# A change to a kernel

A Trainium2 kernel in raw Bass for eight cores. Each change is traced through the code before it is run; then its result is given, and at the end why.

## The inputs

From the reference program:

~~~python
D_MODEL = 1024
BATCH = 1
SEQ = 1024
DEPTH = 1
N_META = 16
HEAD_DIM = 64
CONV_WIDTH = D_MODEL // 4
CONV_HEADS = CONV_WIDTH // HEAD_DIM
CONV_K = 3
POOL_WIDTH = D_MODEL // 4
POOL_WINDOWS = (2, 4, 8, 16)
N_POOL_GROUPS = len(POOL_WINDOWS)
PG = POOL_WIDTH // N_POOL_GROUPS
ATTN_WIDTH = D_MODEL // 2
ATTN_HEADS = ATTN_WIDTH // HEAD_DIM
MIX_WIDTH = CONV_WIDTH + POOL_WIDTH + ATTN_WIDTH
IN_WIDTH = 3 * CONV_WIDTH + POOL_WIDTH + 3 * ATTN_WIDTH
D_FF = 4 * D_MODEL
Q_BLOCK = 128
EPS = 1e-6
SPLITS = (CONV_WIDTH, 2 * CONV_WIDTH, 3 * CONV_WIDTH,
          3 * CONV_WIDTH + POOL_WIDTH,
          3 * CONV_WIDTH + POOL_WIDTH + ATTN_WIDTH,
          3 * CONV_WIDTH + POOL_WIDTH + 2 * ATTN_WIDTH)
kernel_name = "hybrid_conv_pool_stickbreak_trunk"
_drawn_inputs = setup_inputs
def setup_inputs(seed: int = 0) -> dict:
    key = jax.random.key(seed)
    ks = jax.random.split(key, 12)
    f32 = jnp.float32
    nrm = lambda k, s: jax.random.normal(k, s, f32)
    return {
        "x": nrm(ks[0], (BATCH, SEQ, D_MODEL)),
        "meta_tokens": nrm(ks[1], (N_META, D_MODEL)),
        "g_mix": 1.0 + 0.02 * nrm(ks[2], (DEPTH, D_MODEL)),
        "w_in": nrm(ks[3], (DEPTH, D_MODEL, IN_WIDTH)) * D_MODEL ** -0.5,
        "w_conv": nrm(ks[4], (DEPTH, CONV_K, CONV_WIDTH)) * CONV_K ** -0.5,
        "w_pool": nrm(ks[5], (DEPTH, N_POOL_GROUPS, PG, PG)) * PG ** -0.5,
        "pool_scale": 1.0 + 0.02 * nrm(ks[6], (DEPTH, POOL_WIDTH)),
        "w_out": nrm(ks[7], (DEPTH, MIX_WIDTH, D_MODEL)) * MIX_WIDTH ** -0.5,
        "g_mlp": 1.0 + 0.02 * nrm(ks[8], (DEPTH, D_MODEL)),
        "w_up": nrm(ks[9], (DEPTH, D_MODEL, D_FF)) * D_MODEL ** -0.5,
        "w_down": nrm(ks[10], (DEPTH, D_FF, D_MODEL)) * D_FF ** -0.5,
        "g_final": 1.0 + 0.02 * nrm(ks[11], (D_MODEL,)),
    }
def setup_inputs(seed=0):
    import zlib
    import numpy as np
    out = dict(_drawn_inputs(seed))
    spreads = {}
    factors = {'meta_tokens': 2.744,
     'g_mix': 2.988,
     'pool_scale': 31.506,
     'g_mlp': 13.403,
     'g_final': 7.973}
    for name, (base, spread) in spreads.items():
        noise = np.random.default_rng([zlib.crc32(name.encode()), seed]).standard_normal(out[name].shape)
        drawn = base * np.exp(spread * noise) if base else spread * noise
        out[name] = __import__('jax').numpy.asarray(drawn.astype(out[name].dtype))
    for name, factor in factors.items():
        out[name] = (out[name] * factor).astype(out[name].dtype)
    return out
~~~

## The kernel

This version passes the check below. Parts that the changes do not touch are left out, as marked.

~~~python
from contextlib import ExitStack
import concourse.bass as bass
from concourse import mybir
F32 = mybir.dt.float32
F32R = mybir.dt.float32r
BF16 = mybir.dt.bfloat16
ALU = mybir.AluOpType
AXIS = mybir.AxisListType
ACT = mybir.ActivationFunctionType
P = 128
BANK = 512
EPS = 1e-6
CORES = 8
D, SEQ, N_META, D_FF = 1024, 1024, 16, 4096
HD, CONV, POOL, ATTN = 64, 256, 256, 512
WINDOWS = (2, 4, 8, 16)
MASKED = -float(2 ** 40)
KT = D // P
LP = N_META + SEQ
NB = SEQ // P
OWN = P // NB
HALO = 2 * OWN
PAIRS = ATTN // P
PW = 2 * P
Z_BANKS = (2, 3, 4, 7)
Z_RING = len(Z_BANKS)
Y_BANK = 5
OUT_BANKS = (6, 1)
UP_BANKS = (0, 7, 2)
TURN_BANKS = (3, 4)
H_BANKS = (3, 2, 4, 5)
SUM_BANKS = (5, 6)
V_CHUNKS = 4
Q_AT = V_CHUNKS
POOL_AT = Q_AT + PAIRS
K_AT = POOL_AT + 2
CONV_UNITS = [("cc", 0), ("cx", 0), ("cb", 0), ("cc", 1), ("cx", 1), ("cb", 1)]
CONV_AT = K_AT + PAIRS
OUT_AT = CONV_AT + len(CONV_UNITS)
DEEP_AT = OUT_AT + 3
MLP_AT = OUT_AT + KT
FG = D_FF // BANK
MLP = [("up", f, j) for j0 in (0, 2) for f in (0, 1) for j in (j0, j0 + 1)] + [("up", 2, j) for j in range(4)]
for _f in range(3, FG):
    MLP += [("down", _f - 3, j) for j in range(4)] + [("up", _f, j) for j in range(4)]
MLP += [("down", _f, j) for _f in range(FG - 3, FG) for j in range(4)]
CHUNKS = MLP_AT + len(MLP)
CW = 1024
WHOLE_KEYS = 3
K_SPLIT = N_META + P * WHOLE_KEYS
Q_WHOLE = PW - 2 * OWN * WHOLE_KEYS
HEAD_X = 272
HEAD_G = BANK + HEAD_X
HEAD_W = HEAD_G + D // P
ROW_RING = 4
ROW_OWN, ROW_META, ROWS = NB, NB + 1, NB + 2
G_MIX, G_MLP, SCALE, TAPS, NVEC = 0, 8, 16, 18, 24
def chunk_of(kind, f, j):
    return MLP_AT + MLP.index((kind, f, j))
def trunk(nc, head_in, xt, x_rows, vecs, w_pool, g_final, w_all, out):
    cursor = [-(-nc.sbuf_base // 64) * 64]
    def region(size):
        start = cursor[0]
        cursor[0] += -(-size // 32) * 32
        return start
    def at(name, shape, dt, offset):
        return nc.alloc_sbuf_tensor_at(name, shape, dt, offset=offset)
    XT = region(2 * KT * LP * 4)
    VR = region((NB + 1) * ATTN * 4)
    KR = region(2 * PAIRS * LP * 4)
    QR = region(2 * PAIRS * PW * 4)
    AR = region(2 * V_CHUNKS * CW * 4)
    RB = region(LP * 4)
    KF = region(2 * K_SPLIT * 4)
    RING = region(3 * 2 * CW * 4)
    RAW = region(4 * CW * 4)
    HI_LO = 2 * CW * 4
    RING_B = 3
    RING_C = 7
    FEAT = XT + RING_C * HI_LO
# ... lines 81 to 86 left out
    KHALF = 2 * LP * 4
    x_pack = at("x_pack", [P, 2, KT, P], F32R, KR + 2 * KHALF)
    META_LO = 32
# ... lines 90 to 95 left out
    Q_AT_END = KR + 3 * KHALF + 2 * K_SPLIT * 4 + (LP - K_SPLIT) * 4
# ... lines 97 to 119 left out
    mt_hi = at("mt_hi", [P, 2, BANK], F32R, o + 16384)
    mt_lo = at("mt_lo", [P, 2, BANK], F32R, o + 20480)
    g_final_b = at("g_final_b", [P, D], F32, o + 24576)
    o_sum = at("o_sum", [P, D], F32, o + 28672)
    h = at("h", [P, D], F32, VR)
    junk = at("junk", [P, D], F32, VR + 4096)
    o_buf = at("o_buf", [P, D], F32, VR + 8192)
    o_gain = at("o_gain", [P, D], F32, VR + 12288)
# ... lines 128 to 147 left out
    EXTRA = region(3 * CW * 4)
# ... lines 149 to 151 left out
    RING_DEEP = len(ring_deep)
    def const(name, shape, dt):
        n = 1
        for s in shape[1:]:
            n *= s
        return at(name, shape, dt, region(n * (2 if dt == BF16 else 4)))
# ... lines 158 to 168 left out
    stats = const("stats", [P, 16], F32)
    assert cursor[0] <= nc.sbuf_usable_end, (cursor[0], nc.sbuf_usable_end)
    H_SPLITS = range(MLP_AT, MLP_AT + 6)
    RAW_AT = DEEP_AT + 1
    RAW_RING = (11, 12, 13, 14, 0, 1, 2, 3)
    RAW_DEEP = (4, 5, 6, 11, 12, 13, 14, 0, 1, 2, 7, 8, 9, 10, 3)
    def raw_slot(n):
        if n < POOL_AT:
            return n % 4
        return RAW_RING[(n - POOL_AT) % len(RAW_RING)] if n < RAW_AT else RAW_DEEP[(n - RAW_AT) % len(RAW_DEEP)]
    def raw_before(n):
        return max((i for i in range(n) if raw_slot(i) == raw_slot(n)), default=None)
    def loaded(n):
        return 16 * sum(raw_slot(i) == raw_slot(n) for i in range(n + 1))
    def parts(n):
        if n < V_CHUNKS:
            return tuple(w[:, 2 * n:2 * n + 2, :].rearrange("p k n -> p (k n)") for w in (wv_hi, wv_lo))
        hi, lo = ring_b[n % RING_B] if n < DEEP_AT else ring_deep[(n - DEEP_AT) % RING_DEEP]
        return hi[:], lo[:]
    K_CUTS = [(0, K_SPLIT), (K_SPLIT, 320), (K_SPLIT + 320, 320)]
    ROW_CUTS = [(5, N_META, BANK), (6, N_META + BANK, BANK), (7, 0, N_META)]
    K_UNITS = [("k", p, c) for p in range(PAIRS) for c in range(3)]
    UNITS = [("pool", 0), ("pool", 1)] + K_UNITS[:2] + [("map", 0)] + K_UNITS[2:] + CONV_UNITS
    UNIT_ATTN = UNITS.index(("k", 2, 0))
    UNIT_CONV = UNITS.index(("cc", 0))
    X_PARTS = [(0, 0, HEAD_X), (0, HEAD_X, 256), (0, HEAD_X + 256, LP - HEAD_X - 256)] + [(1, 0, LP - BANK), (1, LP - BANK, BANK)]
    X_PARTS += [(k, 0, LP) for k in range(2, KT)]
    FIRST = sum(k == 0 for k, _, _ in X_PARTS)
    WARM_STEPS = 10
    def value_raw(k):
        return head[:, 0:ATTN] if k == 0 else raw[k // 2][:, (k % 2) * ATTN:(k % 2 + 1) * ATTN]
    def x_part(i):
        k, c0, w = X_PARTS[i]
        return head[:, ATTN:ATTN + w] if i == 0 else x_raw[:, k, c0:c0 + w]
    def x_gain(k):
        return head[:, HEAD_G + k:HEAD_G + k + 1]
    TILES = [(7, 6, 5), (4,), (3,), (2,), (1,), (0,), (-1,)]
    NT = len(TILES)
    SLOTS = 2 * NT
    WHOLE_FROM = NT
    def first(b):
        return max(b, 0)
    def width(b):
        return PW - 2 * OWN * first(b)
    def rows(b):
        return P if b >= 0 else N_META
    def keys(b):
        return slice(N_META + P * b, N_META + P * (b + 1)) if b >= 0 else slice(0, N_META)
    def offset(t, b):
        return sum(2 * width(i) for i in TILES[t % NT] if i > b)
    def cols(t):
        return sum(2 * width(i) for i in TILES[t % NT])
    def trows(t):
        return rows(TILES[t % NT][-1])
    def piece(view, t, b, a):
        o = offset(t, b) + a * width(b)
        return view[0:rows(b), o:o + width(b)]
    def both(view, t, b):
        o = offset(t, b)
        return view[0:rows(b), o:o + 2 * width(b)].rearrange("p (a n) -> p a n", a=2)
    STEPS = [(u, k) for u in range(UNIT_ATTN, len(UNITS)) for k in range(KT)]
    SHARES = {-1: 12, 0: 12, 1: 12, 2: 12, 3: 8, 4: 8, 5: 8, 6: 8, 7: 8, 8: 8}
    OUT_SLOTS = {0: 10, 1: 11, 2: 12, 3: 13}
    def steps_in(s):
        begin = sum(n for i, n in SHARES.items() if i < s)
        return STEPS[begin:begin + SHARES.get(s, 0)]
    def units_in(s):
        return [u for u, k in steps_in(s) if k == KT - 1]
    def out_in(s):
        return [k for k, i in OUT_SLOTS.items() if i == s]
    def chunk_unit(u):
        kind, i = UNITS[u][:2]
        return {"pool": POOL_AT, "k": K_AT}[kind] + i if kind in ("pool", "k") else CONV_AT + u - UNIT_CONV
    def halved(u):
        return UNITS[u][0] == "k" and UNITS[u][2] == 0
    def k_rank(u):
        return sum(halved(i) for i in range(u))
    def last_unit(n):
        return max(u for u in range(len(UNITS)) if UNITS[u][0] != "map" and chunk_unit(u) == n)
    def splits_after(u):
        return [n for n in range(POOL_AT + RING_B, DEEP_AT) if last_unit(n - RING_B) == u]
    EARLY_SPLITS = {11: (0, 1), 12: (2, 3), 13: (4,)}
    def splits_in(s):
        return ([n for u in units_in(s - 1) for n in splits_after(u)] + [DEEP_AT + i for i in EARLY_SPLITS.get(s, ())])
    SPLITS = list(range(Q_AT, POOL_AT + RING_B)) + [n for u in range(UNIT_ATTN) for n in splits_after(u)]
    SPLITS += [n for s in range(SLOTS) for n in splits_in(s)] + list(range(H_SPLITS[0], CHUNKS))
    assert sorted(SPLITS) == list(range(Q_AT, CHUNKS))
    def split_rank(n):
        return SPLITS.index(n) + 1
    def quarter(i):
        return slice((i % 2) * PW, (i % 2 + 1) * PW)
    AHEAD = 4
    LAST_TURN = chunk_of("up", FG - 1, 3) + AHEAD + 4
    UP_END = {chunk_of("up", f, 3): f for f in range(FG)}
    with ExitStack() as ctx:
        psum = ctx.enter_context(nc.psum_tensor("psum", [P, 8, BANK], F32))
        def sem(name):
            return ctx.enter_context(nc.semaphore(name))
# ... lines 267 to 273 left out
        hi_done, lo_done, out_used, mlp_used = sem("hi_done"), sem("lo_done"), sem("out_used"), sem("mlp_used")
# ... lines 275 to 279 left out
        v_ready, v_saved = sem("v_ready"), sem("v_saved")
        q_part, q_saved, q_turned, q_hi_made, q_lo_made, q_tail_made = (
            sem("q_part"), sem("q_saved"), sem("q_turned"), sem("q_hi_made"), sem("q_lo_made"), sem("q_tail_made"))
        proj_ready, proj_free, k_hi_made, k_lo_made = sem("proj_ready"), sem("proj_free"), sem("k_hi_made"), sem("k_lo_made")
        pooled_made, mixed_split = sem("pooled_made"), sem("mixed_split")
        z_ready, abs_made, exp_made, ln_made, sp_made, sp_split = (
            sem("z_ready"), sem("abs_made"), sem("exp_made"), sem("ln_made"), sem("sp_made"), sem("sp_split"))
        later_zero, later_added, sp_hi_made = sem("later_zero"), sem("later_added"), sem("sp_hi_made")
        l_hi_made, l_lo_made = sem("l_hi_made"), sem("l_lo_made")
        s_ready, a_made, a_used = sem("s_ready"), sem("a_made"), sem("a_used")
        y_hi_made, y_lo_made = sem("y_hi_made"), sem("y_lo_made")
        part_ready, h_added, h_turned, hf_made, ht_hi_made, ht_lo_made = (
            sem("part_ready"), sem("h_added"), sem("h_turned"), sem("hf_made"), sem("ht_hi_made"), sem("ht_lo_made"))
        up_ready, relu_made, m_squared, m_turned, mt_hi_made, mt_lo_made = (
            sem("up_ready"), sem("relu_made"), sem("m_squared"), sem("m_turned"), sem("mt_hi_made"), sem("mt_lo_made"))
        ss2_made, sum_ready, o_summed, ms3_made, sd3_made, r3_made, gained, stored = (
            sem("ss2_made"), sem("sum_ready"), sem("o_summed"), sem("ms3_made"), sem("sd3_made"), sem("r3_made"),
            sem("gained"), sem("stored"))
        o_made = [sem("o_made0"), sem("o_made1")]
        def used(n):
            if n < POOL_AT:
                return q_part, n - Q_AT + 1
            if n < OUT_AT:
                return proj_ready, last_unit(n) + 1
            if n < MLP_AT - 2:
                return out_used, n - OUT_AT + 1
            if n < MLP_AT:
                return part_ready, 2
            kind, f, j = MLP[n - MLP_AT]
            if kind == "up" and j == 3:
                return up_ready, f + 1
            return mlp_used, sum(MLP[i][0] == "down" or MLP[i][2] < 3 for i in range(n - MLP_AT + 1))
        block = ctx.enter_context(nc.Block())
        @block.sync
        def _(sp_eng):
            def load_chunk(n):
                before = raw_before(n)
                if before is not None and before < V_CHUNKS:
                    sp_eng.wait_ge(wv_lo_done, 2 * before + 2)
                elif before is not None:
                    sp_eng.wait_ge(lo_done, split_rank(before))
                elif raw_slot(n) == 14:
                    sp_eng.wait_ge(v_ready, NB + 1)
                elif 4 <= raw_slot(n) < 11:
                    sp_eng.wait_ge(z_ready, NT if raw_slot(n) < 7 else SLOTS)
                sp_eng.dma_start(raw[raw_slot(n)][:], w_all[n]).then_inc(raw_loaded[raw_slot(n)], 16)
            def load_x(i):
                k, c0, w = X_PARTS[i]
                sp_eng.dma_start(x_raw[:, k, c0:c0 + w], xt[:, k, c0:c0 + w]).then_inc(x_loaded[i], 16)
            def load_row(i):
                if i >= ROW_RING:
                    sp_eng.wait_ge(sq_made, i - ROW_RING + 1)
                n = N_META if i == ROW_META else P
                sp_eng.dma_start(row[i % ROW_RING][0:n, :], x_rows[i, 0:n, :]).then_inc(row_loaded[i % ROW_RING], 16)
            sp_eng.dma_start(head[:], head_in).then_inc(head_loaded, 16)
            for i in range(1, FIRST):
                load_x(i)
            sp_eng.dma_start(raw[0][:, ATTN:CW], w_all[0, :, ATTN:CW]).then_inc(raw_loaded[0], 16)
            sp_eng.wait_ge(head_loaded, 16)
            load_x(FIRST)
            load_x(FIRST + 1)
            sp_eng.wait_ge(x_loaded[FIRST - 1], 16)
            for j in range(1, V_CHUNKS):
                load_chunk(j)
                if j == 1:
                    sp_eng.wait_ge(x_loaded[FIRST + 1], 16)
                load_x(FIRST + 2 * j)
                load_x(FIRST + 2 * j + 1)
            sp_eng.dma_start(vec[:], vecs).then_inc(vec_loaded, 16)
            sp_eng.wait_ge(consts_made, 1)
            for g in range(len(WINDOWS)):
                r = (g % 2) * HD
                sp_eng.dma_start(pool_w[r:r + HD, g // 2, r:r + HD], w_pool[g]).then_inc(map_loaded, 16)
            for i in range(ROW_RING):
                load_row(i)
            for n in range(Q_AT, CHUNKS):
                load_chunk(n)
                if n == Q_AT:
                    for i in range(ROW_RING, ROWS):
                        load_row(i)
                if n == MLP_AT - 1:
                    sp_eng.wait_ge(proj_free, len(UNITS))
                    sp_eng.dma_start(x_tok[:], x_rows[ROW_OWN]).then_inc(x_tok_loaded, 16)
                if n == MLP_AT + 24:
                    sp_eng.wait_ge(y_lo_made, 4)
                    sp_eng.dma_start(g_final_b[:], g_final.partition_broadcast(P)).then_inc(g_final_loaded, 16)
            for n in range(2):
                sp_eng.wait_ge(o_made[n], 1)
                sp_eng.dma_start(out[:, n * BANK:(n + 1) * BANK], o_buf[:, n * BANK:(n + 1) * BANK]).then_inc(stored, 16)
            sp_eng.wait_ge(stored, 32)
        @block.gpsimd
        def _(pool):
            steps = [0]
            def link(ins):
                steps[0] += 1
                ins.then_inc(pool_step, 1)
                pool.wait_ge(pool_step, steps[0])
            nc.gpsimd.memset(pool_w[:], 0.0).then_inc(consts_made, 1)
            link(nc.gpsimd.memset(ones[:], 1.0))
            for eye in (ident, ident_bf):
                link(nc.gpsimd.memset(eye[:], 0.0))
                nc.gpsimd.affine_select(out=eye[:], in_=eye[:], compare_op=ALU.not_equal, fill=1.0, base=0,
                                        pattern=[[-1, P]], channel_multiplier=1).then_inc(consts_made, 1)
            link(nc.gpsimd.memset(mask_bf[:], 0.0))
            for j in range(4):
                nc.gpsimd.affine_select(out=mask_bf[:, j, :], in_=mask_bf[:, j, :], compare_op=ALU.is_gt, fill=MASKED,
                                        base=P - OWN, pattern=[[1, OWN]], channel_multiplier=-1).then_inc(consts_made, 1)
            link(nc.gpsimd.memset(neg_f[:], -1.0))
# ... lines 388 to 390 left out
            for q in (q_hi, q_lo):
                nc.gpsimd.memset(q[:].bitcast(F32), 0.0).then_inc(consts_made, 1)
            pool.wait_ge(x_lo_done, len(X_PARTS))
            nc.gpsimd.memset(q_tail[:], 0.0).then_inc(consts_made, 1)
            def split_k(u):
                _, p, c = UNITS[u]
                c0, w = K_CUTS[c]
                pool.wait_ge(k_hi_made, k_rank(u) + 1)
                nc.gpsimd.tensor_tensor(k_hl[p][:, 1, c0:c0 + w], kf[:, k_rank(u) % 2, 0:w], k_hl[p][:, 0, c0:c0 + w].bitcast(F32),
                                        ALU.subtract).then_inc(k_lo_made, 1)
# ... lines 401 to 441 left out
        def _(act):
            def split_hi(n):
                act.wait_ge(raw_loaded[raw_slot(n)], loaded(n))
                if n >= DEEP_AT + RING_C:
                    act.wait_ge(*used(n - RING_DEEP))
                elif n >= DEEP_AT:
                    act.wait_ge(proj_ready, len(UNITS))
                elif n >= Q_AT + RING_B:
                    act.wait_ge(*used(n - RING_B))
                nc.scalar.activation(parts(n)[0], raw[raw_slot(n)][:], ACT.Copy).then_inc(hi_done, 1)
            def square(i):
                n = N_META if i == ROW_META else P
                col = 0 if i == ROW_META else i + 1
                act.wait_ge(row_loaded[i % ROW_RING], 16 * (i // ROW_RING + 1))
                act.wait_ge(sq_zero, 1)
                v = row[i % ROW_RING][0:n, :]
                nc.scalar.activation(v, v, ACT.Square, accum_out=r_tok[0:n, col:col + 1]).then_inc(sq_made, 1)
            nc.scalar.preload_act_table_set("sqrt_and_others")
            for k in range(KT):
                if k == 1 or k and k % 2 == 0:
                    act.wait_ge(raw_loaded[raw_slot(k // 2)], loaded(k // 2))
                if k >= 1:
                    nc.scalar.activation(wv_hi[:, k, :], value_raw(k), ACT.Copy).then_inc(wv_hi_done, 1)
                for i, (kk, c0, w) in enumerate(X_PARTS):
                    if kk != k:
                        continue
                    act.wait_ge(head_loaded if i == 0 else x_loaded[i], 16)
                    nc.scalar.activation(xt_hl[:, 0, k, c0:c0 + w], x_part(i), ACT.Copy, scale=x_gain(k)).then_inc(x_hi_done, 1)
            for i in range(ROW_RING):
                square(i)
# ... lines 472 to 474 left out
            act.wait_ge(ms_ready, 1)
            nc.scalar.activation(r_tok[:], r_tok[:], ACT.Sqrt).then_inc(sd_ready, 1)
            split_hi(5)
            act.wait_ge(x_lo_done, len(X_PARTS))
            split_hi(6)
            act.wait_ge(r_tok_made, 1)
            act.wait_ge(sq_made, ROWS)
            def save_v(b, n):
                act.wait_ge(v_ready, n + 1)
                nc.scalar.activation(v_all[:, b + 1, :], psum[:, b, :], ACT.Copy, scale=r_tok[:, b + 1:b + 2]).then_inc(v_saved, 1)
            for b in range(NB):
                save_v(b, b)
# ... lines 487 to 494 left out
            nc.scalar.activation(q_tok[:], psum[:, 3, :], ACT.Copy,
                                 scale=r_tok[:, NB + 1:NB + 2]).then_inc(q_saved, 1)
            split_hi(POOL_AT + 2)
            def k_high(u):
                _, p, c = UNITS[u]
                c0, w = K_CUTS[c]
                act.wait_ge(proj_free, u + 1)
                nc.scalar.activation(k_hl[p][:, 0, c0:c0 + w], kf[:, k_rank(u) % 2, 0:w], ACT.Copy).then_inc(k_hi_made, 1)
            def queries_hi():
                act.wait_ge(q_turned, 1)
                act.wait_ge(consts_made, 11)
                for j in range(2):
                    r = slice(HD * j, HD * (j + 1))
                    nc.scalar.activation(q_tail[r, :, :].rearrange("p a (b t) -> p a b t", t=2 * OWN)[..., j * OWN:(j + 1) * OWN],
                                         psum[r, 4, :].rearrange("p (a b t) -> p a b t", a=PAIRS, b=NB)[:, :, WHOLE_KEYS:, :],
                                         ACT.Copy, scale=HD ** -0.5).then_inc(q_tail_made, 1)
                    nc.scalar.activation(q_hi[r, :, :].rearrange("p a (b t) -> p (a b) t", b=NB)[:, :, j * OWN:(j + 1) * OWN],
                                         psum[r, 4, :].rearrange("p (b t) -> p b t", t=OWN), ACT.Copy,
                                         scale=HD ** -0.5).then_inc(q_hi_made, 1)
            for u in range(UNIT_ATTN):
                for n in splits_after(u):
# ... lines 516 to 524 left out
            def soft(t):
# ... lines 526 to 535 left out
                act.wait_ge(abs_made, t + 1)
                nc.scalar.activation(v, v, ACT.Exp, scale=-1.0).then_inc(exp_made, 1)
                act.wait_ge(exp_made, t + 1)
                nc.scalar.activation(v, v, ACT.Ln, bias=1.0).then_inc(ln_made, 1)
            def weights(t):
                act.wait_ge(s_ready, t + 1)
                if t >= 2:
                    act.wait_ge(a_used, t - 1)
                r, w = trows(t), cols(t)
                src, dst = psum[0:r, Z_BANKS[t % Z_RING], 0:w], a_buf[0:r, t % 2, 0:w]
                nc.scalar.activation(dst, src, ACT.Exp).then_inc(a_made, 1)
            def features_hi(g):
                act.wait_ge(a_used, NT * (g + 1))
                if g == 0:
                    act.wait_ge(z_ready, NT)
                else:
                    act.wait_ge(proj_ready, len(UNITS))
                for j in range(2):
                    r = slice(HD * j, HD * (j + 1))
                    dst = feat_attn[g][r, 0].rearrange("p a (b t) -> p (a b) t", b=NB)
                    src = psum[r, Y_BANK, :].rearrange("p (b t) -> p b t", t=2 * OWN)[:, :, j * OWN:(j + 1) * OWN]
                    nc.scalar.activation(dst, src, ACT.Copy).then_inc(y_hi_made, 1)
            soft(0)
            soft(1)
# ... lines 560 to 571 left out
            def turned_hi(i):
                act.wait_ge(hf_made, i + 1)
                nc.scalar.activation(ht_hi[:, 2 * i:2 * i + 2, :].rearrange("p k t -> p (k t)"), hf[:, i // 2, quarter(i)],
                                     ACT.Copy).then_inc(ht_hi_made, 1)
            def mt_high(f):
                act.wait_ge(m_turned, f + 1)
                if f >= 2:
                    act.wait_ge(*used(chunk_of("down", f - 2, 3)))
                nc.scalar.activation(mt_hi[:, f % 2, :], psum[:, TURN_BANKS[f % 2], :], ACT.Copy).then_inc(mt_hi_made, 1)
            for n in H_SPLITS[:4]:
                split_hi(n)
# ... lines 583 to 588 left out
            for n in range(H_SPLITS[-1] + 1, CHUNKS):
                split_hi(n)
                if n == DEEP_AT + RING_C + 8:
                    act.wait_ge(h_added, 4)
                    nc.scalar.activation(junk[:], h[:], ACT.Square, accum_out=stats[:, 0:1]).then_inc(ss2_made, 1)
                f = UP_END.get(n - AHEAD)
                if f is not None:
                    act.wait_ge(up_ready, f + 1)
                    if f >= 2:
                        act.wait_ge(m_turned, f - 1)
                    nc.scalar.activation(m_buf[:, f % 2, :], psum[:, UP_BANKS[f % 3], :], ACT.Relu).then_inc(relu_made, 1)
                    act.wait_ge(relu_made, f + 1)
                    nc.scalar.activation(m_buf[:, f % 2, :], m_buf[:, f % 2, :], ACT.Square).then_inc(m_squared, 1)
                    if f >= 1:
                        mt_high(f - 1)
                if n == LAST_TURN:
                    mt_high(FG - 1)
            nc.scalar.preload_act_table_set("sqrt_and_others")
            for n in range(2):
                act.wait_ge(o_summed, n + 1)
                act.wait_ge(ss2_made, n + 1)
                nc.scalar.activation(junk[:, n * BANK:(n + 1) * BANK], o_sum[:, n * BANK:(n + 1) * BANK], ACT.Square,
                                     accum_out=stats[:, 4 + n:5 + n]).then_inc(ss2_made, 1)
            act.wait_ge(ms3_made, 1)
            act.wait_ge(ss2_made, 3)
            nc.scalar.activation(stats[:, 7:8], stats[:, 5:6], ACT.Sqrt, bias=stats[:, 6:7], scale=1.0 / D).then_inc(sd3_made, 1)
            act.wait_ge(r3_made, 1)
            act.wait_ge(gained, 2)
            nc.scalar.activation(o_buf[:, BANK:D], o_gain[:, BANK:D], ACT.Copy, scale=stats[:, 8:9]).then_inc(o_made[1], 1)
        @block.vector
        def _(dve):
            steps = [0]
            def link(ins):
                steps[0] += 1
                ins.then_inc(dve_step, 1)
                dve.wait_ge(dve_step, steps[0])
            def split_lo(n):
                hi, lo = parts(n)
                dve.wait_ge(hi_done, split_rank(n))
                nc.vector.tensor_tensor(lo, raw[raw_slot(n)][:], hi.bitcast(F32), ALU.subtract).then_inc(lo_done, 1)
            nc.vector.memset(r_tok[:], 0.0).then_inc(sq_zero, 1)
            nc.vector.memset(zeros_bf[:], 0.0).then_inc(zeros_made, 1)
            dve.wait_ge(head_loaded, 16)
            nc.vector.tensor_copy(wv_hi[:, 0, :], value_raw(0)).then_inc(wv_first_made, 1)
            for k in range(KT):
                if k == 0:
                    dve.wait_ge(wv_first_made, 1)
# ... lines 636 to 638 left out
                for i, (kk, c0, w) in enumerate(X_PARTS):
# ... lines 640 to 642 left out
                    nc.vector.scalar_tensor_tensor(xt_hl[:, 1, k, c0:c0 + w], x_part(i), x_gain(k), xt_hl[:, 0, k, c0:c0 + w].bitcast(F32),
                                                   ALU.mult, ALU.subtract).then_inc(x_lo_done, 1)
            dve.wait_ge(consts_made, 2)
            nc.vector.tensor_scalar(neg_one[:], ones[:], -1.0, None, ALU.mult).then_inc(tri_made, 1)
            nc.vector.tensor_copy(ones_r[:], ones[:])
            dve.wait_ge(x_lo_done, len(X_PARTS))
            for x in range(2):
                src = xt_hl[:, x, :, N_META:LP].rearrange("p k (b t) -> p k b t", t=P)[..., P - OWN:P]
# ... lines 651 to 657 left out
            def own(n):
                return r_row[:, N_META:LP].rearrange("p (b t) -> p b t", t=P)[:, :, P - n:P]
            def unit_psum(u, n):
                return psum[:, u % 2, 0:NB * n].rearrange("p (b t) -> p b t", b=NB)
            split_lo(Q_AT)
            dve.wait_ge(sq_made, ROWS)
            nc.vector.tensor_scalar(r_tok[:], r_tok[:], 1.0 / D, EPS, ALU.mult, ALU.add).then_inc(ms_ready, 1)
            dve.wait_ge(sd_ready, 1)
            nc.vector.reciprocal(r_tok[:], r_tok[:]).then_inc(r_tok_made, 1)
            dve.wait_ge(r_tok_made, 1)
            link(nc.vector.tensor_copy(r_tok_hi[:], r_tok[:, 0:NB + 1]))
            link(nc.vector.tensor_tensor(r_tok_lo[:], r_tok[:, 0:NB + 1], r_tok_hi[:].bitcast(F32), ALU.subtract))
            for r, d in ((r_tok_hi, diag_hi), (r_tok_lo, diag_lo)):
                nc.vector.tensor_tensor(d[:, N_META:LP].rearrange("p (b t) -> p b t", t=P),
                                        r[:, 1:NB + 1].bitcast(F32).unsqueeze(2).broadcast_to([P, NB, P]),
                                        ident[:].unsqueeze(1).broadcast_to([P, NB, P]), ALU.mult).then_inc(diag_made, 1)
                nc.vector.tensor_scalar(d[0:N_META, 0:N_META], ident[0:N_META, 0:N_META], r[0:N_META, 0:1].bitcast(F32), None,
                                        ALU.mult).then_inc(diag_made, 1)
            for n in (Q_AT + 1, Q_AT + 2):
                split_lo(n)
            dve.wait_ge(v_meta_made, 1)
            nc.vector.tensor_tensor(v_meta[0:N_META, :], v_meta[0:N_META, :], psum[0:N_META, 2, :], ALU.add).then_inc(v_meta_made, 1)
            split_lo(Q_AT + 3)
            split_lo(POOL_AT)
            for i, (bank, c0, w) in enumerate(ROW_CUTS):
                dve.wait_ge(row_ready, 1)
                nc.vector.tensor_copy(r_row[:, c0:c0 + w], psum[:, bank, 0:w]).then_inc(r_ready, 1)
            for n in range(POOL_AT + 1, POOL_AT + RING_B):
                split_lo(n)
            dve.wait_ge(r_ready, len(ROW_CUTS))
            def save_k(u):
                _, p, c = UNITS[u]
                c0, w = K_CUTS[c]
                dve.wait_ge(proj_ready, u + 1)
                if halved(u):
                    if k_rank(u) >= 2:
                        dve.wait_ge(k_lo_made, k_rank(u) - 1)
                    dst = kf[:, k_rank(u) % 2, 0:w]
                else:
                    dst = k_tail[p][:, c0 - K_SPLIT:c0 - K_SPLIT + w]
                nc.vector.tensor_tensor(dst, psum[:, u % 2, 0:w], r_row[:, c0:c0 + w], ALU.mult).then_inc(proj_free, 1)
            def queries_lo():
                for j in range(2):
                    r = slice(HD * j, HD * (j + 1))
                    hi, lo = (q[r, :, :].rearrange("p a (b t) -> p (a b) t", b=NB)[:, :, j * OWN:(j + 1) * OWN]
                              for q in (q_hi, q_lo))
                    dve.wait_ge(q_hi_made, j + 1)
                    nc.vector.scalar_tensor_tensor(lo, psum[r, 4, :].rearrange("p (b t) -> p b t", t=OWN), HD ** -0.5,
                                                   hi.bitcast(F32), ALU.mult, ALU.subtract).then_inc(q_lo_made, 1)
            def mix_pool(u, j):
                link(nc.vector.tensor_tensor(un[:], unit_psum(u, HALO), own(HALO), ALU.mult))
                nc.vector.sem_inc(proj_free, 1)
                H = HALO
# ... lines 711 to 737 left out
            def convolve(j):
                w = [vec[:, TAPS + 3 * j + i:TAPS + 3 * j + i + 1] for i in range(3)]
                link(nc.vector.tensor_scalar(conv[:], prod[:, :, 0:OWN], w[0], None, ALU.mult))
                for i in (1, 2):
                    link(nc.vector.scalar_tensor_tensor(conv[:], prod[:, :, i:i + OWN], w[i], conv[:], ALU.mult, ALU.add))
                link(nc.vector.tensor_tensor(conv[:], conv[:], own(OWN), ALU.mult))
            def save_mixer(u):
                kind, j = UNITS[u]
                dve.wait_ge(proj_ready, u + 1)
                if kind == "map":
                    for j in range(2):
                        link(nc.vector.tensor_scalar(mixed[:, 2 + j, :], psum[:, u % 2, j * P:(j + 1) * P],
                                                     vec[:, SCALE + j:SCALE + j + 1], None, ALU.mult))
                    nc.vector.sem_inc(proj_free, 1)
                elif kind == "pool":
                    mix_pool(u, j)
                else:
                    mix_conv(u, kind, j)
            def split_mixed():
                dve.wait_ge(proj_ready, len(UNITS))
                link(nc.vector.tensor_copy(feat_mixed[:, 0], mixed[:]))
                nc.vector.tensor_tensor(feat_mixed[:, 1], mixed[:], feat_mixed[:, 0].bitcast(F32),
                                        ALU.subtract).then_inc(mixed_split, 1)
# ... lines 761 to 771 left out
            def softplus(t):
# ... lines 773 to 775 left out
                nc.vector.scalar_tensor_tensor(v, psum[0:r, Z_BANKS[t % Z_RING], 0:w], 0.0, v, ALU.max,
                                               ALU.add).then_inc(sp_made, 1)
                if t >= WHOLE_FROM:
                    return
# ... lines 780 to 794 left out
            def features_lo(g):
                for j in range(2):
                    r = slice(HD * j, HD * (j + 1))
                    hi = feat_attn[g][r, 0].rearrange("p a (b t) -> p (a b) t", b=NB)
                    lo = feat_attn[g][r, 1].rearrange("p a (b t) -> p (a b) t", b=NB)
                    src = psum[r, Y_BANK, :].rearrange("p (b t) -> p b t", t=2 * OWN)[:, :, j * OWN:(j + 1) * OWN]
                    dve.wait_ge(y_hi_made, 2 * g + j + 1)
                    nc.vector.tensor_tensor(lo, src, hi.bitcast(F32), ALU.subtract).then_inc(y_lo_made, 1)
            softplus(0)
            for s in range(SLOTS):
# ... lines 805 to 821 left out
            def add_h(i):
                c = slice(i * PW, (i + 1) * PW)
                dve.wait_ge(part_ready, i // 2 + 1)
                nc.vector.tensor_tensor(h[:, c], psum[:, OUT_BANKS[i // 2], quarter(i)], x_tok[:, c], ALU.add).then_inc(h_added, 1)
            def gain_h(i):
                g = vec[:, G_MLP + 2 * i:G_MLP + 2 * i + 2].unsqueeze(2).broadcast_to([P, 2, P])
                dve.wait_ge(h_turned, i + 1)
                nc.vector.tensor_tensor(hf[:, i // 2, quarter(i)].rearrange("p (k t) -> p k t", k=2),
                                        psum[:, H_BANKS[i], 0:PW].rearrange("p (k t) -> p k t", k=2), g,
                                        ALU.mult).then_inc(hf_made, 1)
            def turned_lo(i):
                hi = ht_hi[:, 2 * i:2 * i + 2, :].rearrange("p k t -> p (k t)")
                dve.wait_ge(ht_hi_made, i + 1)
                nc.vector.tensor_tensor(ht_lo[:, 2 * i:2 * i + 2, :].rearrange("p k t -> p (k t)"), hf[:, i // 2, quarter(i)],
                                        hi.bitcast(F32), ALU.subtract).then_inc(ht_lo_made, 1)
            def mt_low(f):
                dve.wait_ge(mt_hi_made, f + 1)
                nc.vector.tensor_tensor(mt_lo[:, f % 2, :], psum[:, TURN_BANKS[f % 2], :], mt_hi[:, f % 2, :].bitcast(F32),
                                        ALU.subtract).then_inc(mt_lo_made, 1)
            dve.wait_ge(x_tok_loaded, 16)
            for n in range(2):
# ... lines 843 to 845 left out
                    add_h(i)
                for i in (2 * n, 2 * n + 1):
                    gain_h(i)
                for i in (2 * n, 2 * n + 1):
                    turned_lo(i)
            for n in H_SPLITS[4:]:
                split_lo(n)
            for n in range(H_SPLITS[-1] + 1, CHUNKS):
                split_lo(n)
                f = UP_END.get(n - AHEAD)
                if f is not None and f >= 1:
                    mt_low(f - 1)
                if n == LAST_TURN:
                    mt_low(FG - 1)
            dve.wait_ge(ss2_made, 1)
            link(nc.vector.tensor_scalar(stats[:, 1:2], stats[:, 0:1], 1.0 / D, EPS, ALU.mult, ALU.add))
            link(nc.vector.reciprocal(stats[:, 2:3], stats[:, 1:2]))
            dve.wait_ge(g_final_loaded, 16)
            for n in range(2):
                c = slice(n * BANK, (n + 1) * BANK)
                dve.wait_ge(sum_ready, n + 1)
                nc.vector.scalar_tensor_tensor(o_sum[:, c], psum[:, SUM_BANKS[n], :], stats[:, 2:3], h[:, c], ALU.mult,
                                               ALU.add).then_inc(o_summed, 1)
                dve.wait_ge(o_summed, n + 1)
                nc.vector.tensor_tensor(o_gain[:, c], o_sum[:, c], g_final_b[:, c], ALU.mult).then_inc(gained, 1)
                if n == 0:
                    dve.wait_ge(ss2_made, 2)
                    nc.vector.tensor_scalar(stats[:, 6:7], stats[:, 4:5], 1.0 / D, EPS, ALU.mult, ALU.add).then_inc(ms3_made, 1)
            dve.wait_ge(sd3_made, 1)
            nc.vector.reciprocal(stats[:, 8:9], stats[:, 7:8]).then_inc(r3_made, 1)
            dve.wait_ge(r3_made, 1)
            nc.vector.tensor_scalar(o_buf[:, 0:BANK], o_gain[:, 0:BANK], stats[:, 8:9], None, ALU.mult).then_inc(o_made[0], 1)
        @block.tensor
        def _(pe):
            def wait_chunk(n):
                pe.wait_ge(lo_done, split_rank(n))
            def value_step(b, bank, k):
                c, m = keys(b), rows(b)
                for i, (x, w) in enumerate(((0, wv_hi), (0, wv_lo), (1, wv_hi))):
                    ins = nc.tensor.matmul(psum[0:m, bank, :], xt_hl[:, x, k, c], w[:, k, :], start=(k == 0 and i == 0),
                                           stop=(k == KT - 1 and i == 2))
                if k == KT - 1:
                    ins.then_inc(v_ready, 1)
            def row_stats():
                pe.wait_ge(diag_made, 4)
                pe.wait_ge(v_saved, NB)
                for bank, c0, w in ROW_CUTS:
                    n = N_META if w == N_META else P
                    for i, d in enumerate((diag_hi, diag_lo)):
                        ins = nc.tensor.matmul(psum[:, bank, 0:w], ones_r[0:n, :], d[0:n, c0:c0 + w], start=(i == 0), stop=(i == 1))
                ins.then_inc(row_ready, 1)
# ... lines 897 to 899 left out
            def part_of(k, b):
                return next(n for n, (kk, c0, w) in enumerate(X_PARTS) if kk == k and keys(b).stop <= c0 + w)
# ... lines 902 to 920 left out
            def own_columns(x, n):
                return x[..., N_META:LP].rearrange("p s (b t) -> p s b t", t=P)[:, :, :, P - n:P]
            pe.wait_ge(v_saved, 4)
            def queries(j):
                n = Q_AT + j
                wait_chunk(n)
                hi, lo = parts(n)
                for k in (2 * j, 2 * j + 1):
                    c = slice((k % 2) * ATTN, (k % 2 + 1) * ATTN)
                    for i, (x, w) in enumerate(((0, hi), (0, lo), (1, hi))):
                        ins = nc.tensor.matmul(psum[:, 3, :], x_pack[:, x, k, :], w[:, c], start=(k == 0 and i == 0),
                                               stop=(k == KT - 1 and i == 2))
                ins.then_inc(q_part, 1)
# ... lines 934 to 937 left out
            def turn_q():
                pe.wait_ge(q_saved, 1)
                pe.wait_ge(v_saved, 5)
                for p in range(PAIRS):
                    ins = nc.tensor.transpose(psum[:, 4, p * P:(p + 1) * P], q_tok[:, p * P:(p + 1) * P], ident[:])
                ins.then_inc(q_turned, 1)
            def project(u, k):
                if UNITS[u][0] == "map":
                    if k == 0:
                        pe.wait_ge(pooled_made, 2)
                        pe.wait_ge(map_loaded, 16 * len(WINDOWS))
                        pe.wait_ge(proj_free, u - 1)
                        for j in range(2):
# ... lines 951 to 1056 left out
            def mix_out(k, n):
                wait_chunk(OUT_AT + k)
                if k == 0:
                    pe.wait_ge(proj_free, len(UNITS))
                if k < 4:
                    pe.wait_ge(mixed_split, 1)
# ... lines 1063 to 1103 left out
            def turn_h(i):
                pe.wait_ge(h_added, i + 1)
                pe.wait_ge(a_made, SLOTS)
                for k in range(2):
                    c = i * PW + k * P
                    ins = nc.tensor.transpose(psum[:, H_BANKS[i], k * P:(k + 1) * P], h[:, c:c + P], ident[:])
                ins.then_inc(h_turned, 1)
            def up(f, j):
                n = chunk_of("up", f, j)
                wait_chunk(n)
                pe.wait_ge(ht_lo_made, j + 1)
                if j == 0 and f >= 3:
                    pe.wait_ge(relu_made, f - 2)
                hi, lo = parts(n)
                for k in range(2):
                    for i, (x, w) in enumerate(((ht_hi, hi), (ht_hi, lo), (ht_lo, hi))):
                        ins = nc.tensor.matmul(psum[:, UP_BANKS[f % 3], :], x[:, 2 * j + k, :], w[:, k * BANK:(k + 1) * BANK],
                                               start=(j == 0 and k == 0 and i == 0), stop=(j == 3 and k == 1 and i == 2))
                ins.then_inc(up_ready if j == 3 else mlp_used, 1)
            def turn_m(f):
                pe.wait_ge(m_squared, f + 1)
                if f >= 2:
                    pe.wait_ge(mt_lo_made, f - 1)
                else:
                    pe.wait_ge(ht_lo_made, 2 * f + 2)
                for k in range(4):
                    ins = nc.tensor.transpose(psum[:, TURN_BANKS[f % 2], k * P:(k + 1) * P], m_buf[:, f % 2, k * P:(k + 1) * P], ident[:])
                ins.then_inc(m_turned, 1)
            def down(f, ns):
                pe.wait_ge(mt_lo_made, f + 1)
                for j in range(4):
                    n = chunk_of("down", f, j)
                    wait_chunk(n)
                    hi, lo = parts(n)
                    for d in ns:
                        c = slice(d * BANK, (d + 1) * BANK)
                        for i, (m, w) in enumerate(((mt_hi, hi), (mt_hi, lo), (mt_lo, hi))):
                            ins = nc.tensor.matmul(psum[:, SUM_BANKS[d], :], m[:, f % 2, j * P:(j + 1) * P], w[:, c],
                                                   start=(f == 0 and j == 0 and i == 0), stop=(f == FG - 1 and j == 3 and i == 2))
                        if f == FG - 1 and j == 3:
                            ins.then_inc(sum_ready, 1)
                    if f < FG - 1:
                        ins.then_inc(mlp_used, 1)
            turn_h(0)
            turn_h(1)
            for k in (6, 7):
                mix_out(k, 1)
            for f in range(2):
                for j in range(2):
                    up(f, j)
                if f == 0:
                    turn_h(2)
                    turn_h(3)
            for f in range(2):
                for j in range(2, 4):
                    up(f, j)
            turn_m(0)
            for f in range(2, FG):
                for j in range(4):
                    up(f, j)
                turn_m(f - 1)
                down(f - 2, (0, 1))
                if f == FG - 1:
                    turn_m(f)
            down(FG - 2, (0, 1))
            for d in range(2):
                down(FG - 1, (d,))
def program(nc):
    def array(name, shape, kind="ExternalInput"):
        return nc.dram_tensor(name, shape, F32, kind=kind).ap()
    trunk(nc, array("head", [P, HEAD_W]), array("xt", [P, KT, LP]), array("x_rows", [ROWS, P, D]), array("vecs", [P, NVEC]),
          array("w_pool", [len(WINDOWS), HD, HD]), array("g_final", [D]), array("w_all", [CHUNKS, P, CW]),
          array("out", [P, D], "ExternalOutput"))
    return nc
def kernel(x, meta_tokens, g_mix, w_in, w_conv, w_pool, pool_scale, w_out, g_mlp, w_up, w_down, g_final):
    import numpy as np
    import concourse.bacc as bacc
    from concourse.bass_utils import run_bass_kernel_spmd
    def tiles(w):
        return np.asarray(w).reshape(-1, P, w.shape[-1]).transpose(1, 0, 2)
    def flat(w):
        return np.ascontiguousarray(w).reshape(P, CW)
    win, wout, wup, wdown = (tiles(np.asarray(w)[0]) for w in (w_in, w_out, w_up, w_down))
    col = {"cb": 0, "cc": CONV, "cx": 2 * CONV, "pool": 3 * CONV, "q": 3 * CONV + POOL}
    col["k"], col["v"] = col["q"] + ATTN, col["q"] + 2 * ATTN
# ... lines 1189 to 1225 left out
~~~

## The check

Each version is built for the chip and then run in the instruction-level simulator with its race detector on. The run must end, and the outputs must be finite and agree with the reference within bounds. A version can fail by a data race, a semaphore race, a deadlock, NaN or inf, wrong values, a read of memory that it has not written, or a refusal by the build. The simulator fills memory that was never written with NaN and refuses most reads of bytes that still belong to an earlier tile.

## Change 1, to the kernel above

~~~diff
--- before.py
+++ after.py
@@ -30,6 +30,8 @@
 TURN_BANKS = (3, 4)
 H_BANKS = (3, 2, 4, 5)
 SUM_BANKS = (5, 6)
+LAST_CUTS = [(0, 512), (512, 256), (768, 256)]
+OUT_CUTS = [(0, 352), (352, 288), (640, 384)]
 V_CHUNKS = 4
 Q_AT = V_CHUNKS
 POOL_AT = Q_AT + PAIRS
@@ -295,7 +297,7 @@
         ss2_made, sum_ready, o_summed, ms3_made, sd3_made, r3_made, gained, stored = (
             sem("ss2_made"), sem("sum_ready"), sem("o_summed"), sem("ms3_made"), sem("sd3_made"), sem("r3_made"),
             sem("gained"), sem("stored"))
-        o_made = [sem("o_made0"), sem("o_made1")]
+        o_made = [sem("o_made0"), sem("o_made1"), sem("o_made2")]
         def used(n):
             if n < POOL_AT:
                 return q_part, n - Q_AT + 1
@@ -363,10 +365,10 @@
                 if n == MLP_AT + 24:
                     sp_eng.wait_ge(y_lo_made, 4)
                     sp_eng.dma_start(g_final_b[:], g_final.partition_broadcast(P)).then_inc(g_final_loaded, 16)
-            for n in range(2):
+            for n, (c0, w) in enumerate(OUT_CUTS[:2]):
                 sp_eng.wait_ge(o_made[n], 1)
-                sp_eng.dma_start(out[:, n * BANK:(n + 1) * BANK], o_buf[:, n * BANK:(n + 1) * BANK]).then_inc(stored, 16)
-            sp_eng.wait_ge(stored, 32)
+                sp_eng.dma_start(out[:, c0:c0 + w], o_buf[:, c0:c0 + w]).then_inc(stored, 16)
+            sp_eng.wait_ge(stored, 16 * len(OUT_CUTS))
         @block.gpsimd
         def _(pool):
             steps = [0]
@@ -604,17 +606,20 @@
                 if n == LAST_TURN:
                     mt_high(FG - 1)
             nc.scalar.preload_act_table_set("sqrt_and_others")
-            for n in range(2):
+            for n, (c0, w) in enumerate(LAST_CUTS):
                 act.wait_ge(o_summed, n + 1)
                 act.wait_ge(ss2_made, n + 1)
-                nc.scalar.activation(junk[:, n * BANK:(n + 1) * BANK], o_sum[:, n * BANK:(n + 1) * BANK], ACT.Square,
+                nc.scalar.activation(junk[:, c0:c0 + w], o_sum[:, c0:c0 + w], ACT.Square,
                                      accum_out=stats[:, 4 + n:5 + n]).then_inc(ss2_made, 1)
-            act.wait_ge(ms3_made, 1)
-            act.wait_ge(ss2_made, 3)
-            nc.scalar.activation(stats[:, 7:8], stats[:, 5:6], ACT.Sqrt, bias=stats[:, 6:7], scale=1.0 / D).then_inc(sd3_made, 1)
+            act.wait_ge(ms3_made, 2)
+            act.wait_ge(ss2_made, 1 + len(LAST_CUTS))
+            nc.scalar.activation(stats[:, 9:10], stats[:, 6:7], ACT.Sqrt, bias=stats[:, 8:9], scale=1.0 / D).then_inc(sd3_made, 1)
             act.wait_ge(r3_made, 1)
-            act.wait_ge(gained, 2)
-            nc.scalar.activation(o_buf[:, BANK:D], o_gain[:, BANK:D], ACT.Copy, scale=stats[:, 8:9]).then_inc(o_made[1], 1)
+            act.wait_ge(gained, len(LAST_CUTS))
+            c0, w = OUT_CUTS[2]
+            nc.scalar.activation(o_buf[:, c0:c0 + w], o_gain[:, c0:c0 + w], ACT.Copy, scale=stats[:, 10:11]).then_inc(o_made[2], 1)
+            act.wait_ge(o_made[2], 1)
+            nc.scalar.dma_start(out[:, c0:c0 + w], o_buf[:, c0:c0 + w]).then_inc(stored, 16)
         @block.vector
         def _(dve):
             steps = [0]
@@ -861,20 +866,25 @@
             link(nc.vector.tensor_scalar(stats[:, 1:2], stats[:, 0:1], 1.0 / D, EPS, ALU.mult, ALU.add))
             link(nc.vector.reciprocal(stats[:, 2:3], stats[:, 1:2]))
             dve.wait_ge(g_final_loaded, 16)
-            for n in range(2):
-                c = slice(n * BANK, (n + 1) * BANK)
+            for n, (c0, w) in enumerate(LAST_CUTS):
+                c = slice(c0, c0 + w)
                 dve.wait_ge(sum_ready, n + 1)
-                nc.vector.scalar_tensor_tensor(o_sum[:, c], psum[:, SUM_BANKS[n], :], stats[:, 2:3], h[:, c], ALU.mult,
-                                               ALU.add).then_inc(o_summed, 1)
+                nc.vector.scalar_tensor_tensor(o_sum[:, c], psum[:, SUM_BANKS[c0 // BANK], c0 % BANK:c0 % BANK + w], stats[:, 2:3], h[:, c],
+                                               ALU.mult, ALU.add).then_inc(o_summed, 1)
                 dve.wait_ge(o_summed, n + 1)
                 nc.vector.tensor_tensor(o_gain[:, c], o_sum[:, c], g_final_b[:, c], ALU.mult).then_inc(gained, 1)
+                if n < 2:
+                    dve.wait_ge(ss2_made, n + 2)
                 if n == 0:
-                    dve.wait_ge(ss2_made, 2)
-                    nc.vector.tensor_scalar(stats[:, 6:7], stats[:, 4:5], 1.0 / D, EPS, ALU.mult, ALU.add).then_inc(ms3_made, 1)
+                    nc.vector.tensor_scalar(stats[:, 7:8], stats[:, 4:5], 1.0 / D, EPS, ALU.mult, ALU.add).then_inc(ms3_made, 1)
+                elif n == 1:
+                    dve.wait_ge(ms3_made, 1)
+                    nc.vector.scalar_tensor_tensor(stats[:, 8:9], stats[:, 5:6], 1.0 / D, stats[:, 7:8], ALU.mult, ALU.add).then_inc(ms3_made, 1)
             dve.wait_ge(sd3_made, 1)
-            nc.vector.reciprocal(stats[:, 8:9], stats[:, 7:8]).then_inc(r3_made, 1)
+            nc.vector.reciprocal(stats[:, 10:11], stats[:, 9:10]).then_inc(r3_made, 1)
             dve.wait_ge(r3_made, 1)
-            nc.vector.tensor_scalar(o_buf[:, 0:BANK], o_gain[:, 0:BANK], stats[:, 8:9], None, ALU.mult).then_inc(o_made[0], 1)
+            for n, (c0, w) in enumerate(OUT_CUTS[:2]):
+                nc.vector.tensor_scalar(o_buf[:, c0:c0 + w], o_gain[:, c0:c0 + w], stats[:, 10:11], None, ALU.mult).then_inc(o_made[n], 1)
         @block.tensor
         def _(pe):
             def wait_chunk(n):
@@ -1129,21 +1139,27 @@
                 for k in range(4):
                     ins = nc.tensor.transpose(psum[:, TURN_BANKS[f % 2], k * P:(k + 1) * P], m_buf[:, f % 2, k * P:(k + 1) * P], ident[:])
                 ins.then_inc(m_turned, 1)
-            def down(f, ns):
+            def finish(c0, w):
+                for j in range(4):
+                    n = chunk_of("down", FG - 1, j)
+                    wait_chunk(n)
+                    hi, lo = parts(n)
+                    for i, (m, x) in enumerate(((mt_hi, hi), (mt_hi, lo), (mt_lo, hi))):
+                        ins = nc.tensor.matmul(psum[:, SUM_BANKS[c0 // BANK], c0 % BANK:c0 % BANK + w], m[:, (FG - 1) % 2, j * P:(j + 1) * P],
+                                               x[:, c0:c0 + w], start=False, stop=(j == 3 and i == 2), skip_group_check=True)
+                ins.then_inc(sum_ready, 1)
+            def down(f):
                 pe.wait_ge(mt_lo_made, f + 1)
                 for j in range(4):
                     n = chunk_of("down", f, j)
                     wait_chunk(n)
                     hi, lo = parts(n)
-                    for d in ns:
+                    for d in range(2):
                         c = slice(d * BANK, (d + 1) * BANK)
                         for i, (m, w) in enumerate(((mt_hi, hi), (mt_hi, lo), (mt_lo, hi))):
                             ins = nc.tensor.matmul(psum[:, SUM_BANKS[d], :], m[:, f % 2, j * P:(j + 1) * P], w[:, c],
-                                                   start=(f == 0 and j == 0 and i == 0), stop=(f == FG - 1 and j == 3 and i == 2))
-                        if f == FG - 1 and j == 3:
-                            ins.then_inc(sum_ready, 1)
-                    if f < FG - 1:
-                        ins.then_inc(mlp_used, 1)
+                                                   start=(f == 0 and j == 0 and i == 0), stop=False, skip_group_check=True)
+                    ins.then_inc(mlp_used, 1)
             turn_h(0)
             turn_h(1)
             for k in (6, 7):
@@ -1162,12 +1178,13 @@
                 for j in range(4):
                     up(f, j)
                 turn_m(f - 1)
-                down(f - 2, (0, 1))
+                down(f - 2)
                 if f == FG - 1:
                     turn_m(f)
-            down(FG - 2, (0, 1))
-            for d in range(2):
-                down(FG - 1, (d,))
+            down(FG - 2)
+            pe.wait_ge(mt_lo_made, FG)
+            for c0, w in LAST_CUTS:
+                finish(c0, w)
 def program(nc):
     def array(name, shape, kind="ExternalInput"):
         return nc.dram_tensor(name, shape, F32, kind=kind).ap()
~~~

### Trace

1. The diff, hunk by hunk.
 - Constants: `LAST_CUTS` cuts the 1024 output columns into 512, 256 and 256. `OUT_CUTS` cuts them into 352, 288 and 384.
 - Semaphores: `o_made` grows from two entries to three.
 - Sync queue: stores the first two output cuts and waits for `stored` at 48.
 - Scalar queue: three Square sums go to `stats` columns 4, 5 and 6. The root goes from column 6 with bias column 8 into column 9. ACT scales cut 2 by column 10 and stores it itself.
 - Vector queue: three passes over `LAST_CUTS` read `psum` banks 5, 6, 6. Partial means go to columns 7 and 8, the reciprocal to column 10, and two `o_buf` writes follow.
 - Tensor queue: `finish(c0, w)` replaces the last `down`. `down(f)` always covers both banks, with `stop=False` and `skip_group_check=True`.
 - Tail: `down(FG - 2)`, a wait for `mt_lo_made` at 8, then three `finish` calls.

2. Ranges. `LAST_CUTS` covers 0-511, 512-767 and 768-1023, so every column is covered once. `OUT_CUTS` covers 0-351, 352-639 and 640-1023, also once. The bank formulas give bank 5 columns 0-511, bank 6 columns 0-255 and bank 6 columns 256-511. No matmul exceeds 512 fp32 and none crosses a bank.

3. Accumulation flags. Does `finish` add to the right sum? FG is 4096/512 = 8. `down(0)` issues `start=True` once per bank, at j=0 and i=0, with 512 columns. Later matmuls use `start=False`, as does every matmul of `finish`. Nothing restarts bank 6 between the two halves, so each half adds the f=7 contribution to the sums of f=0..6. Over j=0..3 each column receives 12 matmuls, which is the count the old `down(7, (d,))` gave. The values on the PE side are right.

4. PE waits and chunk use. `down(6)` increments `mlp_used` once for each of its four chunks; the old code did the same for f < 7. f=7 incremented none before and none now. `used(n)` therefore keeps its counts for every chunk that is reused. The four f=7 chunks are the last loaded, so reading them three times cannot meet a later overwrite. `pe.wait_ge(mt_lo_made, FG)` replaces the wait that `down(7)` contained. `mt_low(FG - 1)` at `LAST_TURN` supplies the eighth increment and does not depend on `finish`.

5. Statistics. Could a column be read too early? `stats` has 16 columns and the highest used is 10. On the first trip ACT waits for `o_summed` 1 and `ss2_made` 1, writes column 4 and raises `ss2_made` to 2. DVE waits for 2, writes column 7, and `ms3_made` becomes 1. On the second trip ACT writes column 5 and raises `ss2_made` to 3. DVE waits for 3 and for `ms3_made` 1, then writes column 8 = column 5/D + column 7. On the last trip ACT writes column 6 and raises `ss2_made` to 4. The root waits for `ms3_made` 2 and for `ss2_made` 1+3 = 4, and computes sqrt(column 6/D + column 8). EPS enters once, in column 7. These waits close the question.

6. Deadlock. At n=0 DVE waits for ACT's square, which needs `o_summed` 1, already issued. At n=1 the same holds with 2. At n=2 DVE has no `ss2_made` wait. ACT's root follows, then DVE's reciprocal through `sd3_made`, then ACT's scale through `r3_made` and `gained` 3. There is no cycle.

7. Output stores. ACT writes `o_buf` 640-1023, raises `o_made[2]`, and waits for it before its own DMA. Sync waits for `o_made[0]` and `o_made[1]` separately. Three DMAs raise `stored` by 16 each, and the one wait asks for all 48, so no partial count can release it. DVE reads `o_gain` 512-639, written at n=1; the Trainium skill's page "VectorE: DVE Perf Modes" warns that the DRAIN alone does not make a same-engine read safe. Here the n=2 operations and the reciprocal stand between, and `dve.wait_ge(r3_made, 1)` waits on a later DVE instruction. ACT's read of `o_gain` 640-1023 has `gained` 3.

8. PSUM between PE and DVE, first trip. `finish(0, 512)` ends with `sum_ready` 1. DVE then reads bank 5 while PE goes on to `finish(512, 256)`, which writes bank 6. Different banks: no conflict.

9. Second trip. `finish(512, 256)` ends with `ins.then_inc(sum_ready, 1)`, value 2. DVE passes `dve.wait_ge(sum_ready, n + 1)` at n=1 and reads `psum[:, 6, 0:256]`, all 128 partitions. PE proceeds at once to `finish(768, 256)`, which writes `psum[:, 6, 256:512]` on all 128 partitions in 12 matmuls. Which wait holds PE back? `finish` contains only `wait_chunk(n)`, and those four values were already met by the previous piece. The tail loop has no wait on `o_summed`. Which wait holds DVE back until `sum_ready` 3? None before the n=2 trip. The two accesses are unordered both ways.

10. Do disjoint columns excuse it? The Trainium skill's page "PSUM — Partial Sum Buffer" says a TensorE write and a VectorE read of one bank and quadrant at the same time collide even at disjoint columns, and that guarding must go by bank and quadrant, not by address. All four quadrants are shared here. DVE may arrive late at n=1, since it first waits for ACT's first square, but that wait says nothing about PE's third piece and orders nothing.

11. Does the old tail have this shape? It had `down(7, (0,))` in bank 5 and `down(7, (1,))` in bank 6: each bank was complete before DVE read it. `turn_h` likewise spreads four 256-column pieces over four banks, `H_BANKS`. The printed split reads `features_hi`/`features_lo` share a bank, but on one partition half the wait for `y_hi_made` orders them, and the two that nothing orders are on different partition halves. The overlap in step 9 is new.

12. Remaining operands. The DVE sum takes one PSUM tensor, `psum`, with `h` in SBUF and a [P, 1] scalar. Matmuls write fp32. The scalar DMA is a plain SBUF to DRAM store of 384 columns. `skip_group_check` is on the matmuls whose group is read in part. No refusal follows from these lines.

13. Weighing. Sums, statistics, stores and progress all close. What stays open is bank 6: the third `finish` writes it while DVE's second read of it is released by `sum_ready` 2, with no wait between them. The forecast is a data race as a PSUM bank conflict. The residual doubt is whether the check tracks conflicts by bank or only by bytes, since the byte ranges are disjoint.

Verdict before the run: it fails with a data race (chance of passing: 22 in 100).

### Result

The version failed with a data race.

~~~text
PsumBankConflict: PSUM bank conflict (core 0): DVE READ(psum) and the earlier PE WRITE(psum) both use PSUM bank 6, partitions 0-31, and nothing orders them: the earlier instruction is PE instruction #1374 and engine DVE is only synchronized with PE instructions through #1362.
Prior Instruction I-3429 :  PE Matmult out=[dt.float32@psum_set+3328:[[4096, 128], [1, 256]]] in=[dt.float32r@rb_hi0_112_set+768:[[1024, 128], [1, 256]], dt.float32r@mt_lo_94_set+896:[[1024, 128], [1, 128]]] start_tensor_calc=False stop_tensor_calc=True tile_size=(128, 128) tile_position=(0, 0)  update:S[sum_ready]++1
Current Instruction I-1652 : DVE TensorScalarPtr wait:S[sum_ready]>=2 out=[dt.float32@o_sum_96_set+512:[[1024, 128], [1, 256]]] in=[dt.float32@psum_set+3072:[[4096, 128], [1, 256]], dt.float32@stats_159_set+2:[[16, 128], [1, 1]], dt.float32@h_97_set+512:[[1024, 128], [1, 256]]] op0=AluOpType.mult reverse0=False op1=AluOpType.add reverse1=False apply_transpose=False is_tensor_scalar_addr=False is_scalar_tensor_tensor=True is_tensor_tensor_scan=False negate_second_output=False  update:S[o_summed]++1
~~~

## Trying a fix

Step 9 found it. I-1652 is DVE's n=1 sum, reading bank 6 columns 0-255 after `sum_ready` 2; I-3429, PE #1374, is the last matmul of `finish(768, 256)`, writing columns 256-511. DVE knows PE only through #1362. PE needs a wait for `o_summed` 2 before that piece.

~~~diff
--- before.py
+++ after.py
@@ -1184,5 +1184,7 @@
             down(FG - 2)
             pe.wait_ge(mt_lo_made, FG)
-            for c0, w in LAST_CUTS:
+            for n, (c0, w) in enumerate(LAST_CUTS):
+                if c0 % BANK:
+                    pe.wait_ge(o_summed, n)
                 finish(c0, w)
 def program(nc):
~~~

Only column 768 is off a bank start, so PE waits for `o_summed` 2 before its third piece, after DVE's second read completes. That read needs `sum_ready` 2 and ACT's first square, neither of which needs the third piece, so no cycle forms. The third `o_summed` increment follows `sum_ready` 3 and thus the wait. The remaining risk is a hidden fault in the new stores or in the partly read group. Chance of passing: 91 in 100.

The patched version passed the check.

The pass confirms that `pe.wait_ge(o_summed, n)` orders the two uses of bank 6 and the check finds no other fault in the stores or the partly read group; the patched version was not run on a chip. The patch cures the fault with a single wait. It gives up the overlap of the third piece with DVE's second sum, and with ACT's first square, for which that sum waits. The printed lines show no other place to mend.

## Why change 1 failed

The rule that decides is that a TensorE write and a VectorE read need an order per bank and quadrant; disjoint columns do not excuse them. The message and the Trainium skill's PSUM page both say so. Before the change, each `sum_ready` count released a whole bank that PE no longer wrote. A chip would be harmed if the accesses overlap: the page measured the collision error and wrong reads, disjoint columns included. This kernel was not run on a chip.

The trace in hindsight. The forecast was right. Steps 9 and 10 decided it: the missing wait and the bank-and-quadrant rule. The result settles step 13's doubt: the check tracks conflicts by bank although the bytes are disjoint. In step 9, "the two accesses" are the vector read of columns 0-255 and the third piece's writes: the wait for `sum_ready` 2 orders only the second piece's matmuls, and those before them, ahead of the read. The patched version adds the wait on `o_summed` that step 9 found missing. Step 11 leaned partly on the old tail, whose printed lines do use one bank per `sum_ready` count.

To carry over. When an accumulation is cut into smaller pieces that are released one by one, check that a wait orders each later piece's writes against the released reader's access wherever both use one bank and quadrant, even at disjoint columns.
